# A change to a kernel

A Trainium2 kernel in Tile. Each change is traced through the code before it is run; then its result is given, and at the end why.

## The inputs

From the reference program:

~~~python
D_MODEL = 1024
BATCH = 1
SEQ = 256
DEPTH = 2
CHUNK = 64
N_MEM = 256
D_MIX = D_MODEL
D_GLA = D_MIX // 2
D_SGU = D_MIX - D_GLA
GLA_HEADS = 4
D_QK = D_GLA // 2
GLA_DK = D_QK // GLA_HEADS
GLA_DV = D_GLA // GLA_HEADS
GATE_RANK = 16
GATE_TEMP = 16.0
SGU_GROUPS = 4
SGU_BLOCK = 128
SGU_CH = D_SGU // SGU_GROUPS
XATTN_HEADS = 4
XATTN_DH = D_MODEL // XATTN_HEADS
N_EXPERTS = 16
N_EXPERT_GROUPS = 4
EXPERTS_PER_GROUP = N_EXPERTS // N_EXPERT_GROUPS
TOP_K = 2
D_EXPERT = D_MODEL // 2
DN_ALPHA = (2.0 * DEPTH) ** 0.25
DN_BETA = (8.0 * DEPTH) ** -0.25
LN_EPS = 1e-5
RMS_EPS = 1e-6
D_IN = 2 * D_QK + 2 * D_GLA + GATE_RANK + 2 * D_SGU
N_EVEN = (DEPTH + 1) // 2
N_ODD = DEPTH // 2
HEAD_DIM = 64
NEG = -1e30
BIG = 1e30
NORM_EPS = 1e-6
N_BUCKETS = 32
MAX_DISTANCE = 1024
N_BIAS_HEADS = 8
NSA_HEADS = 8
NSA_KV_HEADS = 2
NSA_GROUP = NSA_HEADS // NSA_KV_HEADS
CMP_LEN = 32
CMP_STRIDE = 16
CMP_HIDDEN = 256
SLC_BLOCK = 64
SLC_TOPN = 16
NSA_WINDOW = 512
NSA_QBLOCK = 128
def setup_inputs(seed=0):
    out = dict(first_inputs(seed))
    for name, value in second_inputs(seed + 1).items():
        if name != "x":
            out[name + "_2"] = value
    return out
def setup_inputs(seed=0):
    import zlib
    import numpy as np
    out = dict(_drawn_inputs(seed))
    spreads = {}
    factors = {'final_norm_2': 2.877,
     'norm_mix_2': 3.256,
     'nsa_pos_k_2': 8.0,
     'mla_q_norm_2': 6.135,
     'mla_kv_norm_2': 6.065,
     'swa_sinks_2': 8.0}
    for name, (base, spread) in spreads.items():
        noise = np.random.default_rng([zlib.crc32(name.encode()), seed]).standard_normal(out[name].shape)
        drawn = base * np.exp(spread * noise) if base else spread * noise
        out[name] = jnp.asarray(drawn.astype(out[name].dtype))
    for name, factor in factors.items():
        out[name] = (out[name] * factor).astype(out[name].dtype)
    return out
~~~

## The kernel

This version passes the check below. Parts that the changes do not touch are left out, as marked.

~~~python
import math
from contextlib import ExitStack
import numpy as np
import concourse.bass as bass
import concourse.tile as tile
from concourse import mybir
from concourse._compat import with_exitstack
FT = mybir.dt.float32
FR = mybir.dt.float32r
BF = mybir.dt.bfloat16
I32 = mybir.dt.int32
AF = mybir.ActivationFunctionType
OP = mybir.AluOpType
AX = mybir.AxisListType
PSUM = bass.MemoryType.PSUM
T = 256
D = 1024
NK = D // 128
E = 16
# ... lines 20 to 51 left out
def kernel_body(ctx: ExitStack, tc: tile.TileContext, a: dict, out: bass.AP, stop=None, skip=0):
    nc = tc.nc
    V, S, G, PE, SP = nc.vector, nc.scalar, nc.gpsimd, nc.tensor, nc.sync
# ... lines 55 to 61 left out
    def b4(name, shape, dt=FT):
        return act.tile(list(shape), dt, name=name, tag="b4", bufs=4)
    def t2(name, shape, dt=FT):
        return act.tile(list(shape), dt, name=name, tag="t2", bufs=6)
    def t1(name, shape, dt=FT):
        return act.tile(list(shape), dt, name=name, tag="t1", bufs=6)
    def tiny(name, shape, dt=FT):
        return act.tile(list(shape), dt, name=name, tag="tiny", bufs=12)
    def acc(name, shape=(128, 512)):
        return psum.tile(list(shape), FT, name=name, tag="acc", bufs=4)
    def wk(name, shape=(128, 512)):
        return psum.tile(list(shape), FT, name=name, tag="wk", bufs=3)
    def ov(name, shape=(128, 512)):
        return psum.tile(list(shape), FT, name=name, tag="ov", bufs=1)
# ... lines 76 to 105 left out
                w = act.tile([128, 2, 512], FR, name="wp", tag="wp", bufs=5)
# ... lines 107 to 111 left out
        eng.tensor_tensor(lo, src, hi.bitcast(FT), op=OP.subtract)
# ... lines 113 to 122 left out
    def affine(dst, src, scale, bias, eng=None):
# ... lines 124 to 148 left out
    ident = ctile([128, 128], name="ident")
    V.tensor_scalar(ident, jp, 0.0, None, op0=OP.is_equal)
    identr = ctile([128, 128], FR, name="identr")
    V.tensor_copy(identr, ident)
    after = ctile([128, 128], name="after")
    V.tensor_scalar(after, jp, 0.0, None, op0=OP.is_lt)
    V.memset(after[64:128, 0:64], 0.0)
    before = ctile([128, 128], BF, name="before")
    V.tensor_scalar(before, jp, 0.0, None, op0=OP.is_gt)
    flip = ctile([128, 128], name="flip")
    G.iota(flip, pattern=[[1, 128]], base=-127, channel_multiplier=1, allow_small_or_imprecise_dtypes=True)
    V.tensor_scalar(flip, flip, 0.0, None, op0=OP.is_equal)
# ... lines 161 to 172 left out
    slots = ctile([128, 2, 64], name="slots")
    G.iota(slots, pattern=[[0, 2], [1, 64]], base=1, channel_multiplier=0,
           allow_small_or_imprecise_dtypes=True)
    tokid = ctile([128, 1], name="tokid")
    G.iota(tokid, pattern=[[0, 1]], base=0, channel_multiplier=1, allow_small_or_imprecise_dtypes=True)
    zerob = ctile([128, 128], BF, name="zerob")
# ... lines 179 to 190 left out
        for tt in range(2):
# ... lines 192 to 195 left out
        V.tensor_scalar(csn, csn, 1.0, None, op0=OP.add)
        V.reciprocal(csn, csn)
        V.tensor_tensor(cs, csn, col("c", 0, 8), op=OP.mult)
    def tables():
# ... lines 200 to 203 left out
        S.dma_start(rb, bass.AP(tensor=a["rbias"].tensor, offset=a["rbias"].offset, ap=[[0, 128], [E, 2], [1, E]]))
        oh = act.tile([33, 512], FT, name="onehot", tag="t2", bufs=6)
# ... lines 206 to 210 left out
        for n, w in zip(("w_router", "router_w"), raw):
            wr.append(ctile([128, NK, 2 * E], FR, name=n))
            split(wr[-1][:, :, 0:E], wr[-1][:, :, E:2 * E], w)
        vp = wk("vp", (128, 512))
        PE.matmul(vp[0:8, :], tb, oh, start=True, stop=True)
        vr = act.tile([8, 512], FT, name="vr", tag="t2", bufs=6)
        cp(vr, vp[0:8, :])
        S.dma_start(vd, vr)
    def rsqrt(v, n, pre, eps, name="rs"):
        m = tiny(name + "m", [128, n])
        V.tensor_scalar(m, v, pre, eps, op0=OP.mult, op1=OP.add)
        y = tiny(name, [128, n])
        V.tensor_scalar(y.bitcast(I32), m.bitcast(I32), 1, None, op0=OP.arith_shift_right)
        V.tensor_scalar(y.bitcast(I32), y.bitcast(I32), -1.0, 1597463007.0, op0=OP.mult, op1=OP.add)
        V.tensor_scalar(m, m, -0.5, None, op0=OP.mult)
        h = tiny(name + "h", [128, n])
        for _ in range(3):
# ... lines 228 to 235 left out
    def to_T(dst, zs, g, b):
        for q in range(4):
            p = acc("tp", (128, 2, T))
            t = t2("xf", [128, 2, T])
            for j in range(2):
                f = 2 * q + j
                for tt in range(2):
                    PE.transpose(p[:, j, tt * 128:(tt + 1) * 128], zs[tt][:, f * 128:(f + 1) * 128], ident)
# ... lines 244 to 247 left out
    def row_bcast(vec, name):
        t = act.tile([128, D], FT, name=name, tag="b4", bufs=4)
        for q in range(2):
            p = wk("bc", (128, 4, 128))
            for j in range(4):
                PE.transpose(p[:, j, :], vec[:, 4 * q + j:4 * q + j + 1].to_broadcast([128, 128]), ident)
# ... lines 254 to 256 left out
        for tt in range(2):
            SP.dma_start(out[0, tt * 128:(tt + 1) * 128, :], tiles[tt])
    def normalise(x, z, scale, bias, eng):
        for q in range(2):
            s = slice(q * 512, (q + 1) * 512)
            if eng == "S":
                S.activation(z[:, s], x[:, s], AF.Identity, bias=0.0 if bias is None else bias, scale=scale)
            elif bias is None:
                V.tensor_scalar(z[:, s], x[:, s], scale, None, op0=OP.mult)
            else:
                V.tensor_scalar(z[:, s], x[:, s], scale, bias, op0=OP.mult, op1=OP.add)
    def ln_norm(hps, alpha, resid):
        zs = []
        mv = tiny("mv", [128, 2, 2])
        for tt in range(2):
            z = act.tile([128, D], FT, name="z", tag="z", bufs=4)
            st = tiny("st", [128, 2, 6])
            for q in range(2):
                s = slice(q * 512, (q + 1) * 512)
# ... lines 276 to 280 left out
        nb = tiny("nb", [128, 2])
        V.scalar_tensor_tensor(nb, mv[:, :, 0], -1.0, rs, op0=OP.mult, op1=OP.mult)
        for tt in range(2):
# ... lines 284 to 294 left out
    def token_major(zs, l, i, eng=G):
        nonlocal xk
        rows = []
        for j in range(2):
            t = act.tile([128, D], FT, name="lnrow", tag="b4", bufs=4)
            src = a["ln_rows"]
            S.dma_start(t, bass.AP(tensor=src.tensor, offset=src.offset + ((3 * l + i) * 2 + j) * D, ap=[[0, 128], [1, D]]))
            rows.append(t)
        xk = []
        for tt in range(2):
            t = act.tile([128, D], FT, name="xtok", tag="xtok", bufs=2)
# ... lines 306 to 308 left out
    def three(out, lhs, rhs, first, last, **kw):
        for i, (x, y) in enumerate(((0, 0), (0, 1), (1, 0))):
            PE.matmul(out, lhs[x], rhs[y], start=first and i == 0, stop=last and i == 2, **kw)
    def out_proj(o, name, *idx):
        h = [[acc("h") for _ in range(2)] for _ in range(2)]
        for q in range(2):
            for k, wh, wl in cut(name, *idx, cuts=CUT512, i=q):
                for tt in range(2):
                    ts = slice(tt * 128, (tt + 1) * 128)
                    three(h[tt][q], (o[0][:, k, ts], o[1][:, k, ts]), (wh, wl), k == 0, k == NK - 1)
        return h
    def lane(name, shape=(128, 512)):
        turn[2] += 1
        return (wk if turn[2] % 4 else ov)(name, shape)
    def proj_T(w, blocks, src, emit, bank=lane):
        ps = [bank("pj", (128, 2, T)) for _ in range(0, len(blocks), 2)]
        for k, wh, wl in w:
            for j, c in enumerate(blocks):
                cs_ = slice(c, c + 128)
                three(ps[j // 2][:, j % 2, :], (wh[:, cs_], wl[:, cs_]), (src[0][:, k, :], src[1][:, k, :]),
                      k == 0 and j % 2 == 0, k == NK - 1, skip_group_check=True)
        for i, p in enumerate(ps):
            n = min(2, len(blocks) - 2 * i)
            emit(2 * i, n, p[:, :n, :])
    def to(dst, scale=None):
        def emit(j, n, p):
            if scale is None:
                cp(dst[:, j:j + n, :], p)
            else:
                S.activation(dst[:, j:j + n, :], p, AF.Copy, scale=scale)
        return emit
    def proj(w, c0, c1, src, name="pr", bank=lane):
        ps = [bank(name) for _ in range(2)]
        for k, wh, wl in w:
            for tt in range(2):
                ts = slice(tt * 128, (tt + 1) * 128)
                three(ps[tt][:, :c1 - c0], (src[0][:, k, ts], src[1][:, k, ts]), (wh[:, c0:c1], wl[:, c0:c1]),
                      k == 0, k == NK - 1)
        return ps
    def select_top2(p, weigh, name):
        n = 2 * E
        cmp = t1("cmp", [128, 2 * E * 4])
        eq = t1("eq", [128, 2 * E * 4])
        pe = p.rearrange("p t (g e) -> p (t g) e", e=4)
        a0 = pe[:, :, :, None].to_broadcast([128, 8, 4, 4])
        a1 = pe[:, :, None, :].to_broadcast([128, 8, 4, 4])
        c4 = cmp.rearrange("p (g e f) -> p g e f", e=4, f=4)
        e4 = eq.rearrange("p (g e f) -> p g e f", e=4, f=4)
        lo = lower4[:, None, :, :].to_broadcast([128, 8, 4, 4])
        V.tensor_tensor(c4, a1, a0, op=OP.is_gt)
        V.tensor_tensor(e4, a1, a0, op=OP.is_equal)
        V.tensor_tensor(e4, e4, lo, op=OP.mult)
        V.tensor_tensor(c4, c4, e4, op=OP.add)
        rank = tiny("rank", [128, n])
        V.tensor_reduce(rank, cmp.rearrange("p (g f) -> p g f", f=4), axis=AX.X, op=OP.add)
        sel = tiny("sel", [128, n])
        V.tensor_scalar(sel, rank, 2.0, None, op0=OP.is_lt)
        pf = p.rearrange("p t e -> p (t e)")
        sp = tiny("spv", [128, n])
        V.tensor_tensor(sp, sel, pf, op=OP.mult)
        gs = tiny("gs", [128, 8])
        V.tensor_reduce(gs, sp.rearrange("p (g f) -> p g f", f=4), axis=AX.X, op=OP.add)
        g3 = gs.rearrange("p (t g) -> p t g", g=4)
        b0 = g3[:, :, :, None].to_broadcast([128, 2, 4, 4])
        b1 = g3[:, :, None, :].to_broadcast([128, 2, 4, 4])
        gc = tiny("gc", [128, 32])
        ge = tiny("ge", [128, 32])
        gc4 = gc.rearrange("p (t g f) -> p t g f", g=4, f=4)
        ge4 = ge.rearrange("p (t g f) -> p t g f", g=4, f=4)
        lo2 = lower4[:, None, :, :].to_broadcast([128, 2, 4, 4])
        V.tensor_tensor(gc4, b1, b0, op=OP.is_gt)
        V.tensor_tensor(ge4, b1, b0, op=OP.is_equal)
        V.tensor_tensor(ge4, ge4, lo2, op=OP.mult)
        V.tensor_tensor(gc4, gc4, ge4, op=OP.add)
        gr = tiny("gr", [128, 8])
        V.tensor_reduce(gr, gc.rearrange("p (g f) -> p g f", f=4), axis=AX.X, op=OP.add)
        V.tensor_scalar(gr, gr, 1.0, None, op0=OP.is_lt)
        m = tiny("m", [128, 2, E])
        V.tensor_tensor(m.rearrange("p t (g e) -> p (t g) e", e=4), sel.rearrange("p (g e) -> p g e", e=4),
                        gr[:, :, None].to_broadcast([128, 8, 4]), op=OP.mult)
        gate = act.tile([128, 2, E], FT, name="gate", tag="gate", bufs=1)
        V.tensor_tensor(gate, m, weigh, op=OP.mult)
        sm = tiny("gsum", [128, 2])
        V.tensor_reduce(sm, gate, axis=AX.X, op=OP.add)
        V.reciprocal(sm, sm)
        V.tensor_tensor(gate, gate, sm[:, :, None].to_broadcast([128, 2, E]), op=OP.mult)
        return m, gate
    def moe(second, zs, hT, g, b, names, l, between=lambda: None):
        zh, zl = pair("yz", (128, 2, D))
        for tt in range(2):
            V.tensor_copy(zh[:, tt, :], zs[tt])
            G.tensor_tensor(zl[:, tt, :], zs[tt], zh[:, tt, :].bitcast(FT), op=OP.subtract)
        lt = wk("lt", (2 * E, T))
        for k in range(NK):
            for i in range(2):
                PE.matmul(lt, wr[int(second)][:, k, :], hT[i][:, k, :], start=k == 0 and i == 0,
                          stop=k == NK - 1 and i == 1)
        lts = t1("lts", [2 * E, T])
        V.tensor_copy(lts, lt)
        lg = wk("lg", (128, 2, E))
        for tt in range(2):
            PE.matmul(lg[:, tt, :], lts[:, tt * 128:(tt + 1) * 128], twice, start=True, stop=True)
        between()
        p = tiny("prob", [128, 2, E])
        if second:
            aff = tiny("aff", [128, 2, E])
            S.activation(aff, lg, AF.Exp, scale=-1.0)
            V.tensor_scalar(aff, aff, 1.0, None, op0=OP.add)
            V.reciprocal(aff, aff)
            V.tensor_tensor(p, aff, rb[:, 1:2, :].to_broadcast([128, 2, E]), op=OP.add)
            m, gate = select_top2(p, aff, "b")
        else:
            V.tensor_tensor(p, lg, rb[:, 0:1, :].to_broadcast([128, 2, E]), op=OP.add)
            mx = tiny("mx", [128, 2])
            V.tensor_reduce(mx, p, axis=AX.X, op=OP.max)
            V.tensor_tensor(p, p, mx[:, :, None].to_broadcast([128, 2, E]), op=OP.subtract)
# ... lines 425 to 427 left out
            V.tensor_tensor(p, p, mx[:, :, None].to_broadcast([128, 2, E]), op=OP.mult)
            m, gate = select_top2(p, p, "a")
        mb = act.tile([128, 2, E], BF, name="mb", tag="mb", bufs=1)
        V.tensor_copy(mb, m)
        pp = wk("pos", (128, 3, E))
# ... lines 433 to 436 left out
        PE.matmul(pp[:, 2, :], onesb, mb[:, 1, :], start=False, stop=True)
        posm = act.tile([128, 2, E], FT, name="posm", tag="posm", bufs=1)
        V.scalar_tensor_tensor(posm, pp[:, 0:2, :], 1.0, m, op0=OP.add, op1=OP.mult)
        cnt = act.tile([1, E], I32, name="cnt", tag="cnt", bufs=2)
        V.tensor_copy(cnt, pp[0:1, 2, :])
        y = [[acc("y") for _ in range(2)] for _ in range(2)]
        for tt in range(2):
            for c in range(2):
                PE.matmul(y[tt][c], zerob, zerob[:, None, :].to_broadcast([128, 4, 128]), start=True, stop=False, skip_group_check=True)
        def choose(e0, n, pos):
            sel = t2("sel", [128, 2, n * 64], FR)
            for tt in range(2):
                V.tensor_tensor(sel[:, tt, :].rearrange("p (e s) -> p e s", e=n),
                                slots[:, 0:1, :].to_broadcast([128, n, 64]),
                                pos[:, tt, e0:e0 + n, None].to_broadcast([128, n, 64]), op=OP.is_equal)
            return sel
        def gather(sel, xg, w, f0, bank):
            per = 512 // w
            ps = bank("xg", (128, per, w))
            for j in range(per):
                fs = slice((f0 + j) * 128, (f0 + j + 1) * 128)
                for i, z in enumerate((zh, zh, zl, zl)):
                    PE.matmul(ps[:, j, :], z[:, i % 2, fs], sel[:, i % 2, :], start=i == 0, stop=i == 3)
            turn[0] += 1
# ... lines 461 to 546 stand in the diff
            return act.tile([128, NK, 256], FT, name="xg", tag="xh" if i % 2 else "xl", bufs=1)
        xg = slots_of(0)
        for f0 in (0, 2):
            gather(sel, xg, 256, f0, wk)
# ... lines 551 to 557 stand in the diff
            ws = (expert(names[0], l, e), expert(names[1], l, e), expert(names[2], l, e, n=D))
            if i == 2 and e + 2 < E:
                nsel = choose(e + 2, 4, posm)
                nxg = slots_of(e // 4 + 1)
# ... lines 562 to 582 stand in the diff
        wa2 = act.tile([17, 256], FT, name="wa2", tag="wa2", bufs=1)
        S.dma_start(wa2, a["w_a2"][:, l])
        wsT = act.tile([128, 4, 128], FT, name="wsT", tag="wsT", bufs=1)
        S.dma_start(wsT, a["w_s"][:, l])
        V.memset(wsT[64:128, :, 0:64], 0.0)
        tm = t2("tm", [128, 4, 128])
        S.dma_start(tm.rearrange("p a b -> p (a b)"),
                    bass.AP(tensor=a["b_s"].tensor, offset=a["b_s"].offset + 512 * l, ap=[[0, 128], [1, 512]]))
        rw = acc("rw", (128, 4, 128))
        PE.matmul(rw.rearrange("p a b -> p (a b)"), onesf, wsT.rearrange("p g t -> p (g t)"),
                  start=True, stop=True)
        for gi in range(4):
            V.scalar_tensor_tensor(tm[:, gi, :], rw[:, gi, :], col(f"sgu_b{l}", gi), tm[:, gi, :],
                                   op0=OP.mult, op1=OP.add)
        yT = pair("y")
        def wi(i):
            return cut("w_in", l, cuts=IN_CUTS, i=i)
        kt = t2("kt", [128, 2, 256])
        at_ = t1("at", [128, 2, 16])
        for tt, p in enumerate(proj(wi(0), 0, 272, xT, "kp")):
            V.tensor_copy(at_[:, tt, :], p[:, 256:272])
            V.tensor_copy(kt[:, tt, :], p[:, :256])
        pa = acc("pal", (16, T))
        for tt in range(2):
            PE.transpose(pa[:, tt * 128:(tt + 1) * 128], at_[:, tt, :], ident)
        al = t1("al", [17, T])
# ... lines 609 to 611 left out
        for tt in range(2):
            PE.matmul(zp[:, tt, :], al[:, tt * 128:(tt + 1) * 128], wa2, start=True, stop=True)
        lg = t2("lgz", [128, 2, 256])
        S.activation(lg, zp, AF.Abs)
        S.activation(lg, lg, AF.Exp, scale=-1.0)
        S.activation(lg, lg, AF.Ln, bias=1.0)
        V.scalar_tensor_tensor(lg, zp, 0.0, lg, op0=OP.min, op1=OP.subtract)
        qT = t2("qT", [128, 2, T])
        proj_T(wi(1), (0, 128), xT, to(qT, 0.125))
        dp, db = acc("dp", (128, 2, 256)), acc("db", (128, 2, 4))
        for tt in range(2):
# ... lines 623 to 626 left out
        ex = t2("ex", [128, 2, 256])
        S.activation(ex, dp, AF.Exp, scale=1.0 / 16)
        eb = tiny("eb", [128, 2, 2, 2])
        S.activation(eb.rearrange("p t j c -> p t (j c)"), db, AF.Exp, scale=1.0 / 16)
        V.tensor_tensor(ex, kt, ex, op=OP.mult)
        kd = ex
        vt = b4("vt", [128, 2, 512])
        for tt, p in enumerate(proj(wi(2), 0, 512, xT, "vp")):
# ... lines 635 to 637 left out
        for c in range(4):
# ... lines 639 to 644 left out
            sn = t1("state", [128, 2, 128])
# ... lines 646 to 652 left out
            if c == 0:
                op = [acc("o", (128, 2, 2, 128)) for _ in range(2)]
# ... lines 655 to 662 left out
        vs = [t2("vs", [128, 4, 128]) for _ in range(2)]
        st6 = t1("st6", [128, 8, 6])
        mv = tiny("mv4", [128, 8, 2])
        for tt in range(2):
# ... lines 667 to 672 left out
        for tt in range(2):
            for gi in range(4):
                i = 4 * tt + gi
                V.tensor_scalar(vs[tt][:, gi, :], vs[tt][:, gi, :], mv[:, i, 0:1], rs[:, i:i + 1],
                                op0=OP.subtract, op1=OP.mult)
        rp = proj(wi(4), 0, 512, xT, "rp")
        for tt in range(2):
            mp = wk("mp", (128, 4, 128))
            for gi in range(4):
                PE.matmul(mp[:, gi, :], vs[tt][:, gi, :], wsT[:, gi, :], start=True, stop=True)
# ... lines 683 to 685 left out
        ss = tiny("ss", [128, 8])
        for tt in range(2):
            sq = t1("sq", [128, 128])
# ... lines 689 to 691 left out
        V.tensor_scalar(rs, rs, 0.5, None, op0=OP.mult)
        for tt in range(2):
            sr = t2("sr", [128, 512])
            S.activation(sr, rp[tt], AF.Tanh, scale=0.5)
            V.scalar_tensor_tensor(sr, sr, 1.0, rp[tt], op0=OP.add, op1=OP.mult)
            yg = t2("yg", [128, 4, 128])
# ... lines 698 to 700 left out
            tp = acc("ytp", (128, 4, 128))
            for h in range(4):
                PE.transpose(tp[:, h, :], yg[:, h, :], ident)
            for h in range(4):
                V.tensor_scalar(yg[:, h, :], tp[:, h, :], col(f"gla_g{l}", h), None, op0=OP.mult)
            ts = slice(tt * 128, (tt + 1) * 128)
# ... lines 707 to 710 left out
        for tt in range(2):
            ts = slice(tt * 128, (tt + 1) * 128)
# ... lines 713 to 721 left out
    def memory():
        memT = b8("memh", dt=FR), b8("meml", dt=FR)
        load_pair(*memT, a["memT"])
        return memT
    def mem_kv(l, kT=None):
# ... lines 727 to 730 left out
        vm = b8("vm", (128, 2, D))
# ... lines 732 to 740 left out
        fill()
        for q in range(2):
            for tt, p in enumerate(proj(cut("wv_x", l, cuts=CUT512, i=q), 0, 512, memT, "vmp")):
                cp(vm[:, tt, q * 512:(q + 1) * 512], p)
        return kT, vm
    def xattn(l, kT, vm):
        qT = []
        oT = pair("yx")
        def scores(h):
            ps = wk("s", (128, 2, T))
            for tt in range(2):
                for j in range(2):
                    PE.matmul(ps[:, tt, :], qT[2 * h + j][:, tt * 128:(tt + 1) * 128], kT[:, 2 * h + j, :],
                              start=j == 0, stop=j == 1)
            mx = tiny("mxx", [128, 2])
            V.tensor_reduce(mx, ps, axis=AX.X, op=OP.max)
            V.tensor_scalar(mx, mx, -1.0 / 16, None, op0=OP.mult)
            p = t2("p", [128, 2, T])
            sm = tiny("smx", [128, 2])
            for tt in range(2):
                S.activation(p[:, tt, :], ps[:, tt, :], AF.Exp, bias=mx[:, tt:tt + 1], scale=1.0 / 16,
# ... lines 762 to 766 left out
        def values(h, p):
            tp = wk("pt", (128, 2, T))
            for mt in range(2):
                for tt in range(2):
                    PE.transpose(tp[:, mt, tt * 128:(tt + 1) * 128], p[:, tt, mt * 128:(mt + 1) * 128], ident)
            pT = t2("pT", [128, 2, T])
            cp(pT, tp)
            po = wk("po", (128, 2, T))
# ... lines 775 to 779 left out
        ps = []
        for q in range(2):
# ... lines 782 to 784 left out
            ps += [scores(2 * q), scores(2 * q + 1)]
        for h in range(4):
            values(h, ps[h])
# ... lines 788 to 791 left out
    def ada_cut(l, n, pe):
        p = None
        if pe:
            p = ov("ap", (128, 128))
        else:
            s = act.tile([128, 512], FT, name="as", tag="as", bufs=1)
        for k0, t in units("ada_w", l, chunk=n * CW):
            for i in range(t.shape[1]):
                k = k0 + i
                ck = cs[:, k:k + 1]
                if pe:
                    for c in range(4):
                        PE.matmul(p[c * 32:(c + 1) * 32, :], ck.to_broadcast([128, 32]), t[:, i, c * 128:(c + 1) * 128],
                                  start=k == 0, stop=k == NK - 1)
# ... lines 806 to 809 left out
        if not pe:
            yield
            p = ov("ap", (128, 128))
# ... lines 813 to 817 left out
        p = ov("at", (128, 128))
        PE.transpose(p, r, ident)
# ... lines 820 to 826 left out
    def fill(n=1, pe=False):
        for _ in range(n):
            advance()
            while pe and cuts_open:
                advance()
            g = ada_cut(*cuts_left.pop(0), pe)
            next(g)
            cuts_open.append(g)
    def modulation(l, i):
# ... lines 836 to 838 left out
        am = tiny("am", [128, 8])
# ... lines 840 to 848 left out
        for tt in range(2):
# ... lines 850 to 859 left out
        for tt in range(2):
# ... lines 861 to 866 left out
        for tt in range(2):
# ... lines 868 to 892 left out
        S.dma_start(tabs, bass.AP(tensor=a["tabs"].tensor, offset=a["tabs"].offset, ap=[[0, 128], [33, 8], [1, 33]]))
# ... lines 894 to 897 left out
        for tt in range(2):
# ... lines 899 to 912 left out
    class Attend:
# ... lines 914 to 916 left out
        def scores(self):
# ... lines 918 to 921 left out
            for i, h in enumerate(heads):
                ps = wk("as")
# ... lines 924 to 947 left out
        def values(self):
            ss, sm = self.ss, self.sm
            for i, h in enumerate(self.heads):
                for tt, cs_ in PART:
                    V.tensor_scalar(ss[:, i, cs_], ss[:, i, cs_], sm[:, i, tt:tt + 1], None, op0=OP.mult)
                tp = wk("atp", (128, 3, 128))
# ... lines 954 to 956 left out
                pT = t2("apT", [128, 384])
                cp(pT, tp.rearrange("p a b -> p (a b)"))
                o = self.po(h)
                PE.matmul(o, self.vfun(h, 0), pT[:, 0:256], start=self.start, stop=False, skip_group_check=True)
                PE.matmul(o[:, 128:256], self.vfun(h, 1), pT[:, 256:384], start=False, stop=self.stop,
                          skip_group_check=True)
# ... lines 963 to 971 left out
    def half(t, h, *rest):
        s = (h % 2) * 64
        return t[(slice(s, s + 64),) + rest]
    def dup_copy(dst, ps):
        for kv in range(2):
            for c in range(2):
                cp(dst[c * 64:c * 64 + 64, kv, :], ps[kv * 64:kv * 64 + 64, :])
    def even_mixer(hT, vd):
        bc = act.tile([128, 2, 8, 15], FT, name="bc", tag="t1", bufs=6)
        bias = hankel(vd, bc)
        posk = act.tile([128, 2, 2, 16], FT, name="pos", tag="pos", bufs=1)
        S.dma_start(posk, a["nsa_pos"])
        cw2 = act.tile([128, 2, 2, 64], FT, name="cw2", tag="wsT", bufs=1)
# ... lines 985 to 988 left out
        win = [t2("win", [128, 16, 32]) for _ in range(2)]
        for w in win:
            V.memset(w[:, :, 30:32], 0.0)
        ksd, kwd = t2("ksd", [128, 2, T]), t2("kwd", [128, 2, T])
        def emit(j, n, p):
            for m in range(2):
# ... lines 995 to 997 left out
                for kv in range(2):
                    for par in range(2):
                        base = p[kv * 64:kv * 64 + 64, m, par:par + 1]
                        src = bass.AP(tensor=base.tensor, offset=base.offset,
                                      ap=[list(base.ap[0]), [2, 16], [16, 15]])
                        V.tensor_tensor(win[m][par * 64:par * 64 + 64, :, kv * 15:kv * 15 + 15], src,
                                        posk[par * 64:par * 64 + 64, m, par, :, None].to_broadcast([64, 16, 15]),
# ... lines 1005 to 1008 left out
        fill()
        cmpd = act.tile([128, 2, 15], FT, name="kcmp", tag="kcmp", bufs=1)
        vcmp = act.tile([15, 2, 64], FT, name="vcmp", tag="t1", bufs=6)
        for i, name in enumerate(("ck_w1", "cv_w1")):
# ... lines 1013 to 1017 left out
            part = t1("part", [128, 256])
# ... lines 1019 to 1038 left out
        fill()
        vsv, vwv = t1("vsv", [128, 2, 128]), t1("vwv", [128, 2, 128])
        gt = act.tile([128, 2, 8, 3], FT, name="gt", tag="gt", bufs=1)
        for tt, p in enumerate(proj(wi(2), 0, 280, hT, "vwp")):
            S.activation(gt[:, tt].rearrange("p h c -> p (h c)"), p[:, 256:280], AF.Exp, scale=-1.0)
            S.activation(vsv[:, tt, :], p[:, 0:128], AF.Copy)
            S.activation(vwv[:, tt, :], p[:, 128:256], AF.Copy)
        V.tensor_scalar(gt, gt, 1.0, None, op0=OP.add)
# ... lines 1047 to 1051 left out
        V.tensor_scalar(late, tokid, 30.5, None, op0=OP.is_gt)
        V.tensor_scalar(gc[:, :, 0], gc[:, :, 0], late, None, op0=OP.mult)
        oT = pair("ye")
        po = [acc("poA", (128, 2, T)) for _ in range(2)]
        def po_of(h):
            return po[h // 4][(h % 2) * 64:(h % 2) * 64 + 64, (h % 4) // 2, :]
        cps = [wk("cs", (128, 8, 16)) for _ in range(2)]
        for h in range(8):
            for tt in range(2):
                PE.matmul(cps[h % 2][:, (h // 2) * 2 + tt, 0:15], half(qa, h, h // 2, slice(tt * 128, tt * 128 + 128)),
                          half(cmpd, h, h // 4, slice(None)), start=True, stop=True)
        sc = t1("cmps", [128, 8, 2, 15])
# ... lines 1064 to 1066 left out
        cm = tiny("cmm", [128, 8, 2])
        V.tensor_reduce(cm, sc, axis=AX.X, op=OP.max)
        V.tensor_tensor(sc, sc, cm[:, :, :, None].to_broadcast([128, 8, 2, 15]), op=OP.subtract)
        S.activation(sc, sc, AF.Exp)
        V.tensor_reduce(cm, sc, axis=AX.X, op=OP.add)
        V.reciprocal(cm, cm)
        V.tensor_tensor(cm, cm, gc, op=OP.mult)
        V.tensor_tensor(sc, sc, cm[:, :, :, None].to_broadcast([128, 8, 2, 15]), op=OP.mult)
        for h0 in range(0, 8, 2):
            tp = wk("ctp", (15, 2, T))
            for i in range(2):
                for tt in range(2):
                    PE.transpose(tp[:, i, tt * 128:(tt + 1) * 128], sc[:, h0 + i, tt, :], ident)
            pT = t2("cpT", [15, 2, T])
            cp(pT, tp)
            for i in range(2):
                PE.matmul(po_of(h0 + i), vcmp[:, (h0 + i) // 4, :], pT[:, i, :], start=(h0 + i) % 4 < 2, stop=False,
                          skip_group_check=True)
        def branch(br, kd, vv):
            return [Attend([h0, h0 + 1], lambda h: [(half(qa, h, h // 2), half(kd, h, h // 4))],
                           lambda h, s: vv[:, s, (h // 4) * 64:(h // 4) * 64 + 64],
                           lambda h: bias[:, h, :],
                           lambda hs: gt[:, :, hs[0]:hs[-1] + 1, br].rearrange("p t h -> p h t"),
# ... lines 1090 to 1097 left out
        for tt, p in enumerate(proj(wi(5), 0, 512, hT, "vbp", acc)):
            cp(vb[:, tt, :], p)
        fill()
        po2 = [acc("poB", (128, 2, T)) for _ in range(2)]
# ... lines 1102 to 1108 left out
    def odd_mixer(hT, vd):
        bias = hankel(vd)
        near = act.tile([128, 128], FT, name="near", tag="t1", bufs=6)
        V.tensor_scalar(near, jp, 0.0, NEG, op0=OP.is_le, op1=OP.mult)
        V.tensor_tensor(bias[:, :, 0:128], bias[:, :, 0:128], near[:, None, :].to_broadcast([128, 8, 128]),
                        op=OP.add)
        rope = act.tile([128, 2, T], FT, name="rope", tag="t2", bufs=6)
# ... lines 1116 to 1120 left out
        cqT = t2("cqT", [128, 2, T])
        ckT = t1("ckT", [128, T])
        for tt, p in enumerate(proj(wi(0), 0, 384, hT, "cp")):
            r1 = rms_rows(p[:, 0:256], 256)
            r2 = rms_rows(p[:, 256:384], 128)
            cn = t2("cn", [128, 384])
            V.tensor_scalar(cn[:, 0:256], p[:, 0:256], r1, None, op0=OP.mult)
            V.tensor_scalar(cn[:, 256:384], p[:, 256:384], r2, None, op0=OP.mult)
            tp = wk("cnt", (128, 3, 128))
            for j in range(3):
                PE.transpose(tp[:, j, :], cn[:, j * 128:(j + 1) * 128], ident)
            ts = slice(tt * 128, tt * 128 + 128)
            for j in range(2):
                V.tensor_scalar(cqT[:, j, ts], tp[:, j, :], col("qn", j), None, op0=OP.mult)
            V.tensor_scalar(ckT[:, ts], tp[:, 2, :], col("kvn"), None, op0=OP.mult)
        fill()
        qd = b4("qd", [128, 4, T])
        proj_T(wi(1), (0, 128, 256, 384), hT, to(qd, 0.125))
        def rotate(dst, pa, pb):
            ta = t2("ra", [128, 2, T])
# ... lines 1141 to 1143 left out
        kr = t1("kr", [128, T])
        kdd = t2("kdd", [128, 2, T])
        def emit(j, n, p):
            ta = t2("ra", [64, 2, T])
# ... lines 1148 to 1153 left out
        vdv = t1("vdv", [128, 2, 128])
        for tt, p in enumerate(proj(wi(3), 0, 128, hT, "vdp")):
            cp(vdv[:, tt, :], p[:, :128])
        fill()
# ... lines 1158 to 1161 left out
        qr = t2("qr", [128, 2, T])
        for j0 in range(0, 4, 2):
            p = wk("qnp", (128, 2, T))
# ... lines 1165 to 1168 left out
            S.activation(qn[:, j0:j0 + 2, :], p, AF.Copy, scale=sc)
            p = wk("knp", (128, 2, T))
# ... lines 1171 to 1173 left out
        for j in range(2):
            pab = [wk("qrp", (128, 256)) for _ in range(2)]
# ... lines 1176 to 1180 left out
        V.tensor_scalar(qr, qr, sc, None, op0=OP.mult)
        vm = b4("vml", [128, 2, 512])
        for tt in range(2):
            p = wk("vmp")
            PE.matmul(p, ckT[:, tt * 128:(tt + 1) * 128], w[2][:, 512:1024], start=True, stop=True)
            cp(vm[:, tt, :], p)
        causal = act.tile([128, T], FT, name="causal", tag="t1", bufs=6)
        V.memset(causal[:, 0:128], 0.0)
        V.tensor_scalar(causal[:, 128:256], jp, 0.0, NEG, op0=OP.is_gt, op1=OP.mult)
        oT = pair("yo")
        fill()
        po = [acc("poC", (128, 2, T)) for _ in range(2)]
        attend([Attend([h0, h0 + 1], lambda h: [(qn[:, h, :], kn[:, h, :]), (half(qr, h, h // 2), half(kr, h))],
                       lambda h, s: vm[:, s, h * 128:(h + 1) * 128], lambda h: causal, None,
                       lambda h: po[h // 2][:, h % 2, :], True, True) for h0 in range(0, 4, 2)])
        for i in range(2):
            split(oT[0][:, 2 * i:2 * i + 2, :], oT[1][:, 2 * i:2 * i + 2, :], po[i], V)
        po2 = [acc("poD", (128, 2, T)) for _ in range(2)]
        attend([Attend([h0, h0 + 1], lambda h: [(half(qd, h, h // 2), half(kdd, h, h // 4))],
                       lambda h, s: vdv[:, s, (h // 4) * 64:(h // 4) * 64 + 64], lambda h: bias[:, h, :], None,
                       lambda h: po2[h // 4][(h % 2) * 64:(h % 2) * 64 + 64, (h % 4) // 2, :], True, True, pad=pad)
                for h0 in range(0, 8, 2)])
        for i in range(2):
            split(oT[0][:, 4 + 2 * i:6 + 2 * i, :], oT[1][:, 4 + 2 * i:6 + 2 * i, :], po2[i], V)
        return out_proj(oT, "od_w_out")
    def at(s, tiles=None):
        if stop == s:
            dump(tiles or xk)
        return stop == s
    if skip:
        setup()
        list(tables())
# ... lines 1213 to 1219 stand in the diff
        residual_ln(h, l, 0)
        if at(f"mix{l}"):
            return
        h = xattn(l, kT, vm)
        fill(2, True)
        zs = residual_ln(h, l, 1, late=True)
        if stop == f"xattn{l}":
            token_major(zs, l, 1)
        if at(f"xattn{l}"):
            return
        g, b = lncol(l, 1)
        def between():
            fill(2, True)
            token_major(zs, l, 1)
        y = moe(False, zs, xT, g, b, ("w_gate", "w_up", "w_down"), l, between)
        if l + 1 < DEPTH:
            memT, kT = memory(), keys()
            mem_k(l + 1, kT, 0, memT)
        residual_ln(y, l, 2, last=l == DEPTH - 1)
        if at(f"moe{l}"):
            return
    for l in range(DEPTH):
        if skip > 2 + l:
            fill(9)
            continue
        fill(2, True)
# ... lines 1246 to 1249 left out
        if l == 0:
            fill(2, True)
# ... lines 1252 to 1256 left out
        def between():
            nonlocal gB
            if l == 0:
                fill(2, True)
# ... lines 1261 to 1267 left out
    for tt in range(2):
        z = act.tile([128, D], FT, name="z", tag="z", bufs=4)
        for q in range(2):
            s = slice(q * 512, (q + 1) * 512)
# ... lines 1272 to 1297 left out
def _pads():
    o = np.zeros((128, 2, 2, 2, 33), np.float32)
    for i, w in enumerate((512, 128)):
# ... lines 1301 to 1306 left out
def layout(v):
# ... lines 1308 to 1310 left out
    o["x"] = x.reshape(2, 128, D)
    o["xT"] = _lay(x.T, [(0, T)]).reshape(128, NK, T)
    o["memT"] = _lay(v["mem"][0].T, [(0, T)]).reshape(128, NK, T)
# ... lines 1314 to 1322 left out
    o["w_router"] = _lay(v["w_router"], [(0, E)]).reshape(128, NK, E)
    o["router_w"] = _lay(v["router_w_2"], [(0, E)]).reshape(128, NK, E)
    o["rbias"] = np.stack([v["b_router"], v["router_b_2"]])
    for n, m in (("w_gate", "w_gate"), ("w_up", "w_up"), ("w_down", "w_down"),
# ... lines 1327 to 1329 left out
        o[n] = w.reshape(2, E, k, 128, w.shape[3]).transpose(0, 1, 3, 2, 4).reshape(2, E, 128, CW)
    o["ada_w"] = _lays(v["ada_w_2"], ADA_CUTS)
    w = v["ev_w_in_2"][0]
    at = np.cumsum([0, 512, 128, 128, 128, 128, 128, 128, 24, 512, 512, 512])
# ... lines 1334 to 1339 left out
    pos = [v[n][0].reshape(16, 2, 64).transpose(2, 1, 0) for n in ("nsa_pos_k_2", "nsa_pos_v_2")]
    pos = np.stack(pos, 1)
    o["nsa_pos"] = np.concatenate([pos, pos], 0)
# ... lines 1343 to 1373 left out
def build(arrays, stop=None, skip=0):
# ... lines 1375 to 1381 left out
    out = nc.dram_tensor("out_0_dram", [1, T, D], FT, kind="ExternalOutput").ap()
# ... lines 1383 to 1391 left out
~~~

## The check

Each version is built for the chip and then run in the instruction-level simulator with its race detector on. The run must end, and the outputs must be finite and agree with the reference within bounds. A version can fail by a data race, a semaphore race, a deadlock, NaN or inf, wrong values, a read of memory that it has not written, or a refusal by the build. The simulator fills memory that was never written with NaN and refuses most reads of bytes that still belong to an earlier tile. Tile gives a tile its slot at its first write; tiles of one tag take their slots in the order in which the code first writes them, while other ready work may be reordered; a deadlock over slots is found when the kernel is built.

## Change 1, to the kernel above

~~~diff
--- before.py
+++ after.py
@@ -461,86 +461,84 @@
             for j in range(per):
                 f = f0 + j
                 affine(xg[:, f, :], ps[:, j, :], g[:, f:f + 1], b[:, f:f + 1], "SV"[turn[0] % 2])
-        def front(hs, xs, ws, bank, half_way=lambda: None):
-            gu = bank("gu", (128, 2, 256))
+        def front(hs, xs, ws, bank, w=64, half_way=lambda: None):
+            n = 4 * w
+            gu = bank("gu", (128, 2, n))
             for i in range(2):
                 for k in range(NK):
-                    for c in range(2):
-                        PE.matmul(gu[c * 64:(c + 1) * 64, i, :], xs[:, k, :],
-                                  ws[i][k][:, c * 256:(c + 1) * 256], start=k == 0, stop=k == NK - 1)
+                    for c in range(128 // w):
+                        PE.matmul(gu[c * w:(c + 1) * w, i, :], xs[:, k, :], ws[i][k][:, c * n:(c + 1) * n],
+                                  start=k == 0, stop=k == NK - 1)
                     if i == 0 and k == 3:
                         half_way()
             S.activation(hs, gu[:, 0, :], AF.Silu)
             V.tensor_tensor(hs, hs, gu[:, 1, :], op=OP.mult)
-        def turned(hp, hs, bank):
-            tp = bank("ht", (128, 2, 128))
-            for j in range(2):
+        def turned(hp, hs, bank, w=64):
+            n = w // 32
+            tp = bank("ht", (128, n, 128))
+            for j in range(n):
                 PE.transpose(tp[:, j, :], hs[:, j * 128:(j + 1) * 128], ident)
             S.activation(hp, tp, AF.Copy)
-        def down(hp, wd, bank):
-            dn = bank("dn")
+        def down(hp, wd, bank, w=64):
+            m, n = w // 32, 8 * w
+            dn = bank("dn", (128, n))
             for k in range(4):
-                lhs = hp[:, k % 2, (k // 2) * 64:(k // 2) * 64 + 64]
-                for c in range(2):
-                    PE.matmul(dn[c * 64:(c + 1) * 64, :], lhs, wd[k][:, c * 512:(c + 1) * 512], start=k == 0,
-                              stop=k == 3)
+                lhs = hp[:, k % m, (k // m) * w:(k // m + 1) * w]
+                for c in range(128 // w):
+                    PE.matmul(dn[c * w:(c + 1) * w, :], lhs, wd[k][:, c * n:(c + 1) * n], start=k == 0, stop=k == 3)
             return dn
-        def slot_map(e):
+        def slot_map(pos, e, w=64, bank=wk):
             one = t1("one", [128, 2, 128])
             for tt in range(2):
-                V.tensor_scalar(one[:, tt, :], slots.rearrange("p a b -> p (a b)"), posm[:, tt, e:e + 1], None,
-                                op0=OP.is_equal)
-            tp = wk("pt", (128, 3, 128))
+                V.tensor_scalar(one[:, tt, :].rearrange("p (c s) -> p c s", s=w),
+                                slots[:, 0:1, 0:w].to_broadcast([128, 128 // w, w]), pos[tt], None, op0=OP.is_equal)
+            tp = bank("pt", (128, 3, 128))
             for tt in range(2):
                 PE.transpose(tp[:, tt, :], one[:, tt, :], ident)
             for tt in range(2):
                 PE.matmul(tp[:, 2, 0:1], one[:, tt, :], gate[:, tt, e:e + 1], start=tt == 0, stop=tt == 1)
             pt = t1("pmap", [128, 2, 128], FR)
             V.tensor_copy(pt, tp[:, 0:2, :])
-            w = tiny("wcol", [128, 1])
-            V.tensor_copy(w, tp[:, 2, 0:1])
-            return pt, w
-        def finish(dn, w):
-            d = [t2("ds", [128, 512], FR) for _ in range(2)]
-            S.activation(d[0], dn, AF.Copy, scale=w)
-            V.scalar_tensor_tensor(d[1], dn, w, d[0].bitcast(FT), op0=OP.mult, op1=OP.subtract)
+            wc = tiny("wcol", [128, 1])
+            V.tensor_copy(wc, tp[:, 2, 0:1])
+            return pt, wc
+        def finish(dn, wc, w=64):
+            d = [t2("ds", [128, 8 * w], FR) for _ in range(2)]
+            S.activation(d[0], dn, AF.Copy, scale=wc)
+            V.scalar_tensor_tensor(d[1], dn, wc, d[0].bitcast(FT), op0=OP.mult, op1=OP.subtract)
             return d
-        def scatter(pt, d):
+        def scatter(pt, d, w=64):
+            n = 8 * w
             for tt in range(2):
                 for i in range(2):
-                    for c in range(2):
-                        s = slice(c * 64, c * 64 + 64)
-                        PE.matmul(y[tt][c], pt[s, tt, :], d[i][s, :], start=False, stop=False,
+                    for c in range(128 // w):
+                        s = slice(c * w, (c + 1) * w)
+                        o = c * n % 512
+                        PE.matmul(y[tt][c * n // 512][:, o:o + n], pt[s, tt, :], d[i][s, :], start=False, stop=False,
                                   skip_group_check=True)
-        ovx, ovy = (act.tile([128, D], FT, name="ovs", tag="z", bufs=4) for _ in range(2))
-        def overflow(e, j, ws):
-            xo = ovx[:, 0:512].rearrange("p (f s) -> p f s", f=NK)
-            pw = ovx[:, 512:768].rearrange("p (a b) -> p a b", a=2)
-            hs, hp = ovx[:, 768:1024], ovy[:, 0:256].rearrange("p (a b) -> p a b", a=2)
-            pt = ovy[:, 256:512].rearrange("p (a b) -> p a b", a=2)
-            ds = ovy[:, 512:1024]
+        LEVELS = ((64, 32), (96, 64), (160, 64), (224, 32))
+        def overflow(e, level, ws, xo, hs, hp):
+            base, w = LEVELS[level]
+            full = xo, hs, hp
+            xo, hs, hp = xo[:, :, 0:w], hs[:, 0:4 * w], hp[:, 0:w // 32, :]
+            pj = act.tile([128, 2], FT, name="posj", tag="posj", bufs=1)
+            V.tensor_scalar(pj, posm[:, :, e], -float(base), None, op0=OP.add)
             sel = act.tile([128, 2, 64], FR, name="selo", tag="selo", bufs=1)
-            pj = act.tile([128, 2], FT, name="posj", tag="posj", bufs=1)
-            V.tensor_scalar(pj, posm[:, :, e], -64.0 * j, None, op0=OP.add)
-            for tt in range(2):
-                V.tensor_scalar(sel[:, tt, :], slots[:, 0, :], pj[:, tt:tt + 1], None, op0=OP.is_equal)
-                V.tensor_scalar(pw[:, tt, :], slots.rearrange("p a b -> p (a b)"), pj[:, tt:tt + 1],
-                                gate[:, tt, e:e + 1], op0=OP.is_equal, op1=OP.mult)
-            gather(sel, xo, 64, 0, ov)
-            front(hs, xo, ws, ov)
-            turned(hp, hs, ov)
-            tp = ov("pto", (128, 2, 128))
-            for tt in range(2):
-                PE.transpose(tp[:, tt, :], pw[:, tt, :], ident)
-            V.tensor_copy(pt, tp)
-            S.activation(ds, down(hp, ws[2], ov), AF.Copy)
-            for tt in range(2):
-                for c in range(2):
-                    PE.matmul(y[tt][c], pt[c * 64:(c + 1) * 64, tt, :], ds[c * 64:(c + 1) * 64, :],
-                              start=False, stop=False, skip_group_check=True)
-            if j < 3:
-                with tc.If(counts[e] > 64 * (j + 1)):
-                    overflow(e, j + 1, ws)
+            V.tensor_tensor(sel[:, :, 0:w], slots[:, :, 0:w], pj[:, :, None].to_broadcast([128, 2, w]), op=OP.is_equal)
+            ps = ov("xo", (128, NK, w))
+            for f in range(NK):
+                for i, z in enumerate((zh, zh, zl, zl)):
+                    PE.matmul(ps[:, f, :], z[:, i % 2, f * 128:(f + 1) * 128], sel[:, i % 2, 0:w], start=i == 0,
+                              stop=i == 3)
+            V.tensor_tensor(xo, ps, g[:, 0:NK, None].to_broadcast([128, NK, w]), op=OP.mult)
+            V.tensor_tensor(xo, xo, b[:, 0:NK, None].to_broadcast([128, NK, w]), op=OP.add)
+            front(hs, xo, ws, ov, w)
+            pt, wc = slot_map([pj[:, tt:tt + 1] for tt in range(2)], e, w, ov)
+            turned(hp, hs, ov, w)
+            scatter(pt, finish(down(hp, ws[2], ov, w), wc, w), w)
+            if level < 3:
+                with tc.If(counts[e] > LEVELS[level + 1][0]):
+                    overflow(e, level + 1, ws, *full)
         counts = {}
         sel = choose(0, 4, posm)
         def slots_of(i):
@@ -551,7 +549,9 @@
         def rest():
             for f0 in (4, 6):
                 gather(sel, xg, 256, f0, wk)
-        maps = slot_map(0)
+        def mapped(e):
+            return slot_map([posm[:, tt, e:e + 1] for tt in range(2)], e)
+        maps = mapped(0)
         late, back_ = [], None
         for e in range(E):
             i = e % 4
@@ -562,21 +562,22 @@
                 for f0 in range(0, NK, 2):
                     late.append(lambda f0=f0, s_=nsel, x_=nxg: gather(s_, x_, 256, f0, wk))
             hs, hp = t1("hs", [128, 256]), t1("hp", [128, 2, 128])
-            front(hs, xg[:, :, i * 64:(i + 1) * 64], ws, wk, (lambda: None) if e else rest)
+            xs = xg[:, :, i * 64:(i + 1) * 64]
+            front(hs, xs, ws, wk, half_way=(lambda: None) if e else rest)
             if back_:
                 scatter(*back_)
             turned(hp, hs, wk)
             for _ in range(2):
                 if late:
                     late.pop(0)()
-            nmaps = slot_map(e + 1) if e + 1 < E else None
+            nmaps = mapped(e + 1) if e + 1 < E else None
             back_ = (maps[0], finish(down(hp, ws[2], wk), maps[1]))
             maps = nmaps
             if i == 3 and e + 1 < E:
                 sel, xg = nsel, nxg
             counts[e] = nc.values_load(cnt[0:1, e:e + 1], min_val=0, max_val=T)
             with tc.If(counts[e] > 64):
-                overflow(e, 1, ws)
+                overflow(e, 0, ws, xs, hs, hp)
         scatter(*back_)
         return y
     def first_mixer(l):
@@ -1213,7 +1214,7 @@
     kT = None
     for l in range(DEPTH):
         if skip > l:
-            fill(5 + 4 * l)
+            fill(5)
             continue
         h = first_mixer(l)
         kT, vm = mem_kv(l, kT)
~~~

### Trace

1. Hunks in order.
 - `front`, `turned` and `down` take a slot width `w`. `gu`, `ht` and `dn` shrink for w=32.
 - `slot_map` takes positions, a width and a bank. `finish` and `scatter` take `w`, and `scatter` indexes `y[tt][c * n // 512][:, o:o + n]`.
 - `overflow` loses the two `ovs` tiles of tag "z". It works in the expert's own `xs`, `hs`, `hp`, with tags "t1", "t2", "tiny" and the single "ov" bank. `LEVELS` sets base and width.
 - The expert loop calls `mapped(e)`, passes `half_way` by keyword, and calls `overflow(e, 0, ws, xs, hs, hp)`.
 - `fill(5 + 4 * l)` becomes `fill(5)` under `skip > l`.

2. Do the levels cover every token? `posm` is `(pos + 1) * m` and `slots` runs from 1 to 64. The levels hold positions 65..96, 97..160, 161..224 and 225..256. The guards are `> 64`, then `> 96`, `> 160`, `> 224`. An unselected token gives 0 - base, which is negative and matches no slot. T = 256 is covered exactly.

3. Main path, w=64. `front` gives n=256 and two column blocks. `turned` gives n=2. `down` gives m=2, n=512, with lhs columns `(k//2)*64`. `scatter` gives n=512, o=0 and bank `y[tt][c]`. All equal the old values. `one` viewed as [128,2,64] against `slots[:, 0:1, 0:64]` broadcast twice is the old pattern, since both halves of `slots` are equal.

4. Overflow at w=32, shapes. `front` has n=128. Its four blocks write partitions 0, 32, 64 and 96 and read weight columns 0..511. Partition c*32+s holds slot s, features c*128..c*128+127. `turned` transposes one 128x128 block. `down` reads `hp[:, 0, k*32:(k+1)*32]`, which is feature block k. Its rhs pieces are 256 wide and four of them make 1024. The indices agree. Output starts at multiples of 32 are column tiles, which the skill's PSUM page allows to share a bank, since they write disjoint partitions. `ada_cut` also writes `p[c * 32:(c + 1) * 32, :]`.

5. `ps = ov("xo", (128, NK, w))` is 8*64*4 = 2048 bytes at w=64, one bank, and 1024 bytes at w=32. Each f finishes its four matmuls before the next f sets `start`, so clearing the bits harms no open sum. The Vector multiply has one PSUM input (`ps`) and `g` in the other place. The add takes `xo` and `b`. Both broadcasts are [128, NK, w], legal shapes.

6. Does writing `xo` destroy something still needed? `xo` is `xg[:, :, i*64:(i+1)*64]`, read only by the `front` of expert e, already issued. `late` gathers write `nxg`, of the other tag ("xh" against "xl"). At i=3 `xg` is rebound, yet `xs` keeps the old tile. Tile orders the write after the reads, so nothing is lost.

7. Slots of "t1", bufs=6. At the overflow of e the live ones are `hs`, `hp`, the `pmap` held in `back_`, and the `pmap` in `maps` for e+1. That is four. `one` and `pmap` of the level make six. At the next level the previous `one` was last read by its matmul and the previous `pmap` by its `scatter`, both earlier, so two slots are free again. The fit is exact and closes with allocation from a free pool. "t2": `sel`/`nsel` at most two, `back_` two, the level's `ds` two: six at most. "ov" has one buffer. `xo`, `gu`, `pt`, `ht` and `dn` are each fully read before the next is first written, since `front` ends with both reads of `gu` and `slot_map` with both copies out of `tp`. No cycle appears.

8. `scatter` at w=32, by hand, n=256:
 - c=0: rows 0..31, `y[tt][0][:, 0:256]`.
 - c=1: rows 32..63, o = 256, `y[tt][0][:, 256:512]`.
 - c=2: rows 64..95, `y[tt][1][:, 0:256]`.
 - c=3: rows 96..127, `y[tt][1][:, 256:512]`.
 `s = slice(c * w, (c + 1) * w)` slices both operands in the contraction dimension, so each c is a different row tile with K=32. Is anything between c=0 and c=1? They are adjacent in the loop, both on TensorE, both into the bank of `y[tt][0]`, and both write all four quadrants.

9. Does queue order protect them? The Trainium skill's PSUM page says that two TensorE writes from different row tiles of one tiling mode into one bank and quadrant collide, raising the error at four or more fp32 columns per matmul, and that software must order them. Its tensor-engine page has matmuls in different row groups starting about 4 ns apart, so a 256-column write overlaps its neighbour. Disjoint columns do not help, since the collision is by bank. Tile gives two TensorE instructions queue order only and adds no wait across row tiles. No instruction of another engine stands between c=0 and c=1.

10. Did the earlier form have this pair? At w=64, c=0 uses rows 0..63 and `y[tt][0]`, c=1 uses rows 64..127 and `y[tt][1]`: one row tile per bank. The old `overflow` used the same pairing. `cps[h % 2]` also gives each half of the rows its own tile. The w=64 levels 1 and 2 stay clean; levels 0 and 3 do not.

11. Is level 0 reached? It needs an expert with more than 64 tokens. The mean is 256*2/16 = 32, with both picks inside one group of four, over two layers and two routers. The router inputs' values are left out, so a count above 64 is likely, not shown.

12. `fill(5)` runs only with `skip > l`. The default is `skip=0`, so it is not reached.

13. Weighing: arithmetic, coverage, slot counts and operand rules hold. The one fault is the w=32 `scatter`, where row tiles 0 and 32 write `y[tt][0]` back to back, and 64 and 96 write `y[tt][1]`, with nothing ordering them. It should show as a PSUM bank conflict at the first expert that overflows. The remaining doubt is whether any expert passes 64 and whether the detector follows row tiles.

Verdict before the run: it fails with a data race (chance of passing: 24 in 100).

### Result

The version deadlocked.

~~~text
DeadlockException: Deadlock detected!
Tile cw2_26179 (needed by I-26180, InstDMACopy from kernel.py::986) is waiting for a slot of tag 'wsT' of pool 'act' (bufs=1); all of that tag's slots are held by wsT_13227.
Tile w_3827 (needed by I-3828, InstDMACopy from kernel.py::97) is waiting for a slot of tag 'u' of pool 'act' (bufs=10); all of that tag's slots are held by w_2517, w_2519, w_2525, w_2527, w_3177, w_3179, w_3181, w_3187, w_3189, w_3825.
Tile w_3833 (needed by I-3834, InstDMACopy from kernel.py::97) is waiting for a slot of tag 'wp' of pool 'act' (bufs=5); all of that tag's slots are held by w_2521, w_2523, w_3183, w_3185, w_3831.
Tile w_5813 (needed by I-5814, InstDMACopy from kernel.py::97) is waiting for a slot of tag 'z' of pool 'act' (bufs=4); all of that tag's slots are held by w_2529, w_2531, w_4495, w_4497.
Tile w_6461 (needed by I-6462, InstDMACopy from kernel.py::97) is waiting for a slot of tag 'b4' of pool 'act' (bufs=4); all of that tag's slots are held by w_3821, w_3823, w_5165, w_5167.
Tile one_2742 (needed by I-2635, BassTileConditionalBlock from kernel.py::579) is waiting for a slot of tag 't1' of pool 'act' (bufs=6); only 4 of that tag's slots are held (by hp_2534, hs_2533, pmap_2513, pmap_2604), but this control-flow block can't start until as many are free as its body uses.
If the tiles on a line above must be live at the same time, raise bufs= for their tag or give some of them another tag.
  line 1390, in kernel: nc = build(arrays)
  line 1384, in build: with tile.TileContext(nc) as tc:
~~~

## Trying a fix

The "t1" line is the root: `hs_2533`, `hp_2534`, `pmap_2513` and `pmap_2604` hold four of six slots, and the block of expert 0 starts only when as many are free as its body uses. Change 1 made `overflow` call `slot_map`, so four nested levels write `one` and `pmap` each, eight tiles; two free slots do not meet the body's count. The block keeps `hs` and `hp`, and later weight and `cw2` tiles queue behind. `finish` adds eight "t2" tiles likewise. A repair can supply that storage without new "t1", "t2" or "tiny" tiles in the body: `hp` is free for `one` until `turned`, two "z" tiles held `ovs` before and can hold `pmap` and `ds`, `posj` can hold `wcol`. The unordered row tiles of steps 8 to 10 are mended too, by K=64 contractions over zero-filled halves.

~~~diff
--- before.py
+++ after.py
@@ -488,6 +488,6 @@
                     PE.matmul(dn[c * w:(c + 1) * w, :], lhs, wd[k][:, c * n:(c + 1) * n], start=k == 0, stop=k == 3)
             return dn
-        def slot_map(pos, e, w=64, bank=wk):
-            one = t1("one", [128, 2, 128])
+        def slot_map(pos, e, w=64, bank=wk, held=None):
+            one = held[0] if held else t1("one", [128, 2, 128])
             for tt in range(2):
                 V.tensor_scalar(one[:, tt, :].rearrange("p (c s) -> p c s", s=w),
@@ -498,23 +498,33 @@
             for tt in range(2):
                 PE.matmul(tp[:, 2, 0:1], one[:, tt, :], gate[:, tt, e:e + 1], start=tt == 0, stop=tt == 1)
-            pt = t1("pmap", [128, 2, 128], FR)
+            pt = held[1] if held else t1("pmap", [128, 2, 128], FR)
             V.tensor_copy(pt, tp[:, 0:2, :])
-            wc = tiny("wcol", [128, 1])
-            V.tensor_copy(wc, tp[:, 2, 0:1])
+            wc = held[2] if held else tiny("wcol", [128, 1])
+            if w == 64:
+                V.tensor_copy(wc, tp[:, 2, 0:1])
+            else:
+                V.memset(wc, 0.0)
+                for c in range(4):
+                    s = slice(c * w, (c + 1) * w)
+                    V.tensor_copy(wc[s, c % 2:c % 2 + 1], tp[s, 2, 0:1])
             return pt, wc
-        def finish(dn, wc, w=64):
-            d = [t2("ds", [128, 8 * w], FR) for _ in range(2)]
-            S.activation(d[0], dn, AF.Copy, scale=wc)
-            V.scalar_tensor_tensor(d[1], dn, wc, d[0].bitcast(FT), op0=OP.mult, op1=OP.subtract)
+        def finish(dn, wc, w=64, d=None):
+            n = 8 * w
+            if d is None:
+                d = [t2("ds", [128, 512], FR) for _ in range(2)]
+            for o in range(64 // w):
+                s = slice(o * n, (o + 1) * n)
+                S.activation(d[0][:, s], dn, AF.Copy, scale=wc[:, o:o + 1])
+                V.scalar_tensor_tensor(d[1][:, s], dn, wc[:, o:o + 1], d[0][:, s].bitcast(FT), op0=OP.mult,
+                                       op1=OP.subtract)
             return d
-        def scatter(pt, d, w=64):
-            n = 8 * w
+        def scatter(pt, d):
             for tt in range(2):
                 for i in range(2):
-                    for c in range(128 // w):
-                        s = slice(c * w, (c + 1) * w)
-                        o = c * n % 512
-                        PE.matmul(y[tt][c * n // 512][:, o:o + n], pt[s, tt, :], d[i][s, :], start=False, stop=False,
+                    for c in range(2):
+                        s = slice(c * 64, c * 64 + 64)
+                        PE.matmul(y[tt][c], pt[s, tt, :], d[i][s, :], start=False, stop=False,
                                   skip_group_check=True)
+        ovp, ovd = (act.tile([128, D], FR, name="ovs", tag="z", bufs=4) for _ in range(2))
         LEVELS = ((64, 32), (96, 64), (160, 64), (224, 32))
         def overflow(e, level, ws, xo, hs, hp):
@@ -522,8 +532,9 @@
             full = xo, hs, hp
             xo, hs, hp = xo[:, :, 0:w], hs[:, 0:4 * w], hp[:, 0:w // 32, :]
-            pj = act.tile([128, 2], FT, name="posj", tag="posj", bufs=1)
-            V.tensor_scalar(pj, posm[:, :, e], -float(base), None, op0=OP.add)
+            pj = act.tile([128, 4], FT, name="posj", tag="posj", bufs=1)
+            V.tensor_scalar(pj[:, 0:2], posm[:, :, e], -float(base), None, op0=OP.add)
             sel = act.tile([128, 2, 64], FR, name="selo", tag="selo", bufs=1)
-            V.tensor_tensor(sel[:, :, 0:w], slots[:, :, 0:w], pj[:, :, None].to_broadcast([128, 2, w]), op=OP.is_equal)
+            V.tensor_tensor(sel[:, :, 0:w], slots[:, :, 0:w], pj[:, 0:2, None].to_broadcast([128, 2, w]),
+                            op=OP.is_equal)
             ps = ov("xo", (128, NK, w))
             for f in range(NK):
@@ -534,7 +545,8 @@
             V.tensor_tensor(xo, xo, b[:, 0:NK, None].to_broadcast([128, NK, w]), op=OP.add)
             front(hs, xo, ws, ov, w)
-            pt, wc = slot_map([pj[:, tt:tt + 1] for tt in range(2)], e, w, ov)
+            held = (full[2], ovp[:, 0:256].rearrange("p (a b) -> p a b", a=2), pj[:, 2:2 + 64 // w])
+            pt, wc = slot_map([pj[:, tt:tt + 1] for tt in range(2)], e, w, ov, held)
             turned(hp, hs, ov, w)
-            scatter(pt, finish(down(hp, ws[2], ov, w), wc, w), w)
+            scatter(pt, finish(down(hp, ws[2], ov, w), wc, w, [ovd[:, 0:512], ovd[:, 512:1024]]))
             if level < 3:
                 with tc.If(counts[e] > LEVELS[level + 1][0]):
~~~

The blocks now write no new "t1", "t2" or "tiny" tile, so the four held "t1" slots no longer stop them. The two "z" tiles return to the count that passed before. The 32-slot levels zero the half of `ds` that belongs to the other 32 rows, and each bank again receives one row tile. Risks are the left-out weight queue over "z", the longer life of `hs` and `hp`, and operand rules for views of the FR tiles; the odds still favour a pass. Chance of passing: 70 in 100.

The patched version passed the check.

The pass confirms that the build orders the blocks once their scratch tiles are hoisted. It does not show how the count is formed or prove the `scatter` hunk, which no run tested alone; the patched version was not run on a chip. The patch cures the wait and gives up the freed "z" tiles and the K=32 `scatter`. Whether any expert passes 64 tokens in the check's inputs is not shown, so the run may not have executed an overflow body. The eight tiles are not by themselves the number that the block must find free: `selo` and `posj` have `bufs=1`, yet each of the four levels writes a tile of each, and the patched version passed.

## Why change 1 failed

By the message's own rule, a control-flow block starts only when a tag has as many free slots as its body uses. The holders here are freed by the block itself or by work ordered after it, so waiting cannot help. Before the change, `ovx` and `ovy`, made outside the `If`, carried every level's maps and products, so the body took nothing from "t1" or "t2".

On a chip. The build stops while the instructions are being ordered, so no program exists and nothing reaches a chip.

The trace in hindsight. Step 7 went wrong. It found the four live tiles, then wrote "so two slots are free again" for the next level and closed the fit as exact. That assumed that a block may start and find its slots as it goes, as straight code does. A conditional block is scheduled as one unit and has its slots counted before it starts, nested levels included: the two free slots would have met level 0 alone, which writes one `one` and one `pmap`. The "t2" count of step 7, "six at most", rests on the same assumption, since it allows two `ds` tiles where the four levels write eight.

Step 1 recorded the loss of the `ovs` tiles and the new tags, but step 7 drew no warning from it. Step 13 repeated the error when it wrote that the slot counts hold and called the `scatter` the one fault.

Steps 8 to 10 hold as a second fault: two row tiles write one bank and quadrant with nothing but queue order between them. The build stopped before any run could show it. The patched version removes it by construction, with 64 rows per bank and zeros where the other 32 rows' products would fall.

To carry over. When a change moves scratch tiles into a `tc.If` body, above all a recursive one, count each tag's tiles over all nested levels and compare with the slots left free by tiles the body uses or that later code still needs. Where the levels write more tiles of a tag than are free and tiles from outside hold slots of that tag, do not count on recycling inside the block to let it start: make the scratch tiles once, outside it, or give the tag enough slots. A tag that only the block uses can be reused from level to level, as `selo` and `posj` are.
